# Fourier channel stage: block-diagonal products split into two 64-row matmuls over paired PSUM banks, with the ScalarE evacuation re-indexed to match

A Trainium2 kernel in raw Bass, reviewed for correctness before it was run.

## The reference

~~~python
import jax, jax.numpy as jnp
from jax import lax
import numpy as np
D_MODEL = 1024
BATCH = 1
SEQ = 512
DEPTH = 2
GRID_W = 64
CTX_LEN = 256
HEAD_DIM = 64
GROUP_W = D_MODEL // 4
A_HEADS = GROUP_W // HEAD_DIM
A_KV = A_HEADS // 2
B_HEADS = GROUP_W // HEAD_DIM
B_KV = B_HEADS // 2
F_CH = 64
F_GROUPS = GROUP_W // F_CH
R_HEADS = GROUP_W // HEAD_DIM
MIX_W = 4 * GROUP_W
Q_BLOCK = 128
WINDOW = 128
RET_CHUNK = 128
ROPE_THETA = 10000.0
FF_DIM = -(-8 * D_MODEL // (3 * 256)) * 256
ALPHA = (2.0 * DEPTH) ** 0.25
BETA = (8.0 * DEPTH) ** -0.25
NORM_EPS = 1e-6
NEG_INF = -1e30
F32 = jnp.float32
SPLITS = (A_HEADS * HEAD_DIM, A_KV * HEAD_DIM, A_KV * HEAD_DIM,
          B_HEADS * HEAD_DIM, B_KV * HEAD_DIM, B_KV * HEAD_DIM,
          F_GROUPS * F_CH,
          GROUP_W, GROUP_W, GROUP_W, GROUP_W)
SPLIT_IDX = tuple(int(i) for i in np.cumsum(SPLITS)[:-1])
IN_W = sum(SPLITS)
kernel_name = 'hybrid_parallel_group_dit_block'
def layer_norm(x, w=None, b=None):
    xf = x.astype(F32)
    mu = jnp.mean(xf, -1, keepdims=True)
    var = jnp.mean(jnp.square(xf - mu), -1, keepdims=True)
    y = (xf - mu) * lax.rsqrt(var + NORM_EPS)
    if w is not None:
        y = y * w.astype(F32) + b.astype(F32)
    return y.astype(x.dtype)
def rms_norm(x, w):
    xf = x.astype(F32)
    y = xf * lax.rsqrt(jnp.mean(jnp.square(xf), -1, keepdims=True) + NORM_EPS) * w.astype(F32)
    return y.astype(x.dtype)
def modulate(x, shift, scale):
    return layer_norm(x) * (1.0 + scale) + shift
def post_norm(x, y, w, b):
    return layer_norm(ALPHA * x + y, w, b)
def heads(t):
    return t.reshape(t.shape[:-1] + (t.shape[-1] // HEAD_DIM, HEAD_DIM))
def group_q(q, n_kv):
    return q.reshape(q.shape[:2] + (n_kv, q.shape[2] // n_kv, q.shape[3]))
def rope_tables(pos, n_freq):
    inv = ROPE_THETA ** (-jnp.arange(n_freq, dtype=F32) / n_freq)
    ang = pos[:, None] * inv[None, :]
    return jnp.cos(ang), jnp.sin(ang)
def rotate(x, cos, sin):
    f = cos.shape[-1]
    c = cos[None, :, None, :].astype(x.dtype)
    s = sin[None, :, None, :].astype(x.dtype)
    x1, x2 = x[..., :f], x[..., f:]
    return jnp.concatenate([x1 * c - x2 * s, x2 * c + x1 * s], -1)
def rope_2d(x, tab):
    cos_r, sin_r, cos_c, sin_c = tab
    h = x.shape[-1] // 2
    return jnp.concatenate([rotate(x[..., :h], cos_r, sin_r), rotate(x[..., h:], cos_c, sin_c)], -1)
def gqa_attend(q, k, v, sink):
    s = jnp.einsum('bqkgd,bskd->bkgqs', q, k).astype(F32) * (q.shape[-1] ** -0.5)
    if sink is not None:
        snk = jnp.broadcast_to(sink.astype(F32)[None, :, :, None, None], s.shape[:-1] + (1,))
        p = jax.nn.softmax(jnp.concatenate([s, snk], -1), axis=-1)[..., :-1]
    else:
        p = jax.nn.softmax(s, axis=-1)
    o = jnp.einsum('bkgqs,bskd->bqkgd', p.astype(v.dtype), v)
    return o.reshape(o.shape[:2] + (-1,))
def global_attention(q, k, v):
    B, S, KV, G, d = q.shape
    nb = S // Q_BLOCK
    qb = jnp.moveaxis(q.reshape(B, nb, Q_BLOCK, KV, G, d), 1, 0)
    o = lax.map(lambda blk: gqa_attend(blk, k, v, None), qb)
    return jnp.moveaxis(o, 0, 1).reshape(B, S, -1)
def window_attention(q, k, v, k_c, v_c, sink):
    B, S, KV, G, d = q.shape
    nb = S // Q_BLOCK
    w3 = 3 * Q_BLOCK
    lc = k_c.shape[1]
    qb = q.reshape(B, nb, Q_BLOCK, KV, G, d)
    def band(t):
        tp = jnp.pad(t, ((0, 0), (Q_BLOCK, Q_BLOCK), (0, 0), (0, 0))).reshape(B, nb + 2, Q_BLOCK, KV, d)
        return jnp.concatenate([tp[:, :-2], tp[:, 1:-1], tp[:, 2:]], axis=2)
    kw, vw = band(k), band(v)
    scale = d ** -0.5
    s_loc = jnp.einsum('bnqkgd,bnskd->bnkgqs', qb, kw).astype(F32) * scale
    blk = jnp.arange(nb, dtype=jnp.int32)[:, None]
    qpos = blk * Q_BLOCK + jnp.arange(Q_BLOCK, dtype=jnp.int32)[None, :]
    kpos = (blk - 1) * Q_BLOCK + jnp.arange(w3, dtype=jnp.int32)[None, :]
    kp = kpos[:, None, :]
    valid = (jnp.abs(kp - qpos[:, :, None]) <= WINDOW) & (kp >= 0) & (kp < S)
    s_loc = jnp.where(valid[None, :, None, None], s_loc, NEG_INF)
    s_ctx = jnp.einsum('bnqkgd,bskd->bnkgqs', qb, k_c).astype(F32) * scale
    s_snk = jnp.broadcast_to(sink.astype(F32)[None, None, :, :, None, None], s_loc.shape[:-1] + (1,))
    p = jax.nn.softmax(jnp.concatenate([s_loc, s_ctx, s_snk], -1), axis=-1)
    p_loc = p[..., :w3].astype(v.dtype)
    p_ctx = p[..., w3:w3 + lc].astype(v.dtype)
    o = (jnp.einsum('bnkgqs,bnskd->bnqkgd', p_loc, vw)
         + jnp.einsum('bnkgqs,bskd->bnqkgd', p_ctx, v_c))
    return o.reshape(B, S, -1)
def fourier_mix(u, f_mix):
    B, L, _ = u.shape
    ug = u.astype(F32).reshape(B, L, F_GROUPS, F_CH)
    z = jnp.fft.fft2(ug, axes=(1, 3), norm='ortho').real.astype(u.dtype)
    return jnp.einsum('blgc,gce->blge', z, f_mix).reshape(B, L, -1)
def retention_scan(q, k, v, log_g, state0):
    Bn, L, H, _ = q.shape
    n = L // RET_CHUNK
    def chunks(t):
        return t.reshape(Bn, n, RET_CHUNK, H, t.shape[-1]).transpose(1, 0, 3, 2, 4)
    idx = jnp.arange(RET_CHUNK, dtype=F32)
    diff = idx[:, None] - idx[None, :]
    decay_in = jnp.where(diff >= 0, jnp.exp(log_g[:, None, None] * jnp.maximum(diff, 0.0)), 0.0)
    xi = jnp.exp(log_g[:, None] * (idx + 1.0))[None, :, :, None]
    zeta = jnp.exp(log_g[:, None] * (RET_CHUNK - 1.0 - idx))[None, :, :, None]
    g_chunk = jnp.exp(log_g * RET_CHUNK)[None, :, None, None]
    def step(state, blk):
        qi, ki, vi = blk
        inner = jnp.einsum('bhqd,bhsd->bhqs', qi, ki) * decay_in
        o = jnp.einsum('bhqs,bhsv->bhqv', inner, vi) + jnp.einsum('bhqd,bhdv->bhqv', qi, state) * xi
        state = state * g_chunk + jnp.einsum('bhsd,bhsv->bhdv', ki * zeta, vi)
        return state, o
    state, o = lax.scan(step, state0, (chunks(q), chunks(k), chunks(v)))
    return o.transpose(1, 0, 3, 2, 4).reshape(Bn, L, H, v.shape[-1]), state
def retention_state(k, v, log_g):
    L = k.shape[1]
    w = jnp.exp(log_g[:, None] * (L - 1.0 - jnp.arange(L, dtype=F32))[None, :])
    return jnp.einsum('blhd,blhv,hl->bhdv', k, v, w)
def bidir_retention(ql, kl, vl, qc, kc, vc, log_g, need_ctx):
    Bn, _, H, dk = ql.shape
    zeros = jnp.zeros((Bn, H, dk, vl.shape[-1]), F32)
    o_l = 0.0
    o_c = 0.0
    for direction in range(2):
        f = (lambda t: t[:, ::-1]) if direction == 1 else (lambda t: t)
        lg = log_g[direction]
        if need_ctx:
            oc, s_ctx = retention_scan(f(qc), f(kc), f(vc), lg, zeros)
            o_c = o_c + f(oc)
        else:
            s_ctx = retention_state(f(kc), f(vc), lg)
        ol, _ = retention_scan(f(ql), f(kl), f(vl), lg, s_ctx)
        o_l = o_l + f(ol)
    return o_l, (o_c if need_ctx else None)
def retention_out(o, g, gn_w):
    mu = jnp.mean(o, -1, keepdims=True)
    var = jnp.mean(jnp.square(o - mu), -1, keepdims=True)
    on = ((o - mu) * lax.rsqrt(var + NORM_EPS)).reshape(o.shape[:2] + (-1,)) * gn_w.astype(F32)
    return (jax.nn.silu(g.astype(F32)) * on).astype(g.dtype)
def swiglu(h, w_gu, w_dn):
    g, u = jnp.split(h @ w_gu, 2, axis=-1)
    return (jax.nn.silu(g) * u) @ w_dn
def mixer(hl, hc, w_in, a_qn, a_kn, b_sink, f_mix, r_decay, r_gn, w_out, grid_tab, seq_tab, need_ctx):
    pl = jnp.split(hl @ w_in, SPLIT_IDX, axis=-1)
    pc = jnp.split(hc @ w_in, SPLIT_IDX, axis=-1)
    qa = rope_2d(rms_norm(heads(pl[0]), a_qn), grid_tab)
    ka = rope_2d(rms_norm(heads(pl[1]), a_kn), grid_tab)
    ka_c = rms_norm(heads(pc[1]), a_kn)
    va, va_c = heads(pl[2]), heads(pc[2])
    a_l = global_attention(group_q(qa, A_KV), jnp.concatenate([ka, ka_c], 1), jnp.concatenate([va, va_c], 1))
    sink = b_sink.reshape(B_KV, B_HEADS // B_KV)
    qb = rope_2d(heads(pl[3]), grid_tab)
    kb = rope_2d(heads(pl[4]), grid_tab)
    kb_c, vb, vb_c = heads(pc[4]), heads(pl[5]), heads(pc[5])
    b_l = window_attention(group_q(qb, B_KV), kb, vb, kb_c, vb_c, sink)
    f_l = fourier_mix(pl[6], f_mix)
    log_g = jax.nn.log_sigmoid(r_decay.astype(F32))
    cos_t, sin_t = seq_tab
    kscale = HEAD_DIM ** -0.5
    qr = rotate(heads(pl[7]), cos_t, sin_t).astype(F32)
    kr = rotate(heads(pl[8]), cos_t, sin_t).astype(F32) * kscale
    o_l, o_c = bidir_retention(qr, kr, heads(pl[9]).astype(F32),
                               heads(pc[7]).astype(F32), heads(pc[8]).astype(F32) * kscale,
                               heads(pc[9]).astype(F32), log_g, need_ctx)
    r_l = retention_out(o_l, pl[10], r_gn)
    y_l = jnp.concatenate([a_l, b_l, f_l, r_l], -1) @ w_out
    if not need_ctx:
        return y_l, None
    a_c = gqa_attend(group_q(rms_norm(heads(pc[0]), a_qn), A_KV), ka_c, va_c, None)
    b_c = gqa_attend(group_q(heads(pc[3]), B_KV), kb_c, vb_c, sink)
    f_c = fourier_mix(pc[6], f_mix)
    r_c = retention_out(o_c, pc[10], r_gn)
    y_c = jnp.concatenate([a_c, b_c, f_c, r_c], -1) @ w_out
    return y_l, y_c
def setup_inputs(seed: int = 0) -> dict:
    key = jax.random.key(seed)
    ks = jax.random.split(key, 20)
    D = D_MODEL
    def nrm(k, shape, s):
        return jax.random.normal(k, shape, F32) * s
    gamma0 = 1.0 - 2.0 ** (-5.0 - jnp.arange(R_HEADS, dtype=F32))
    decay_logit = jnp.log(gamma0 / (1.0 - gamma0))
    return {
        'x': nrm(ks[0], (BATCH, SEQ, D), 1.0),
        'c': nrm(ks[1], (BATCH, D), 1.0),
        'ctx': nrm(ks[2], (BATCH, CTX_LEN, D), 1.0),
        'c_ctx': nrm(ks[3], (D,), 1.0),
        'w_mod': nrm(ks[4], (DEPTH, D, 6 * D), 0.5 * D ** -0.5),
        'b_mod': nrm(ks[5], (DEPTH, 6 * D), 0.02),
        'w_in': nrm(ks[6], (DEPTH, D, IN_W), D ** -0.5),
        'a_q_norm': 1.0 + nrm(ks[7], (DEPTH, HEAD_DIM), 0.02),
        'a_k_norm': 1.0 + nrm(ks[8], (DEPTH, HEAD_DIM), 0.02),
        'b_sink': nrm(ks[9], (DEPTH, B_HEADS), 0.5),
        'f_mix': nrm(ks[10], (DEPTH, F_GROUPS, F_CH, F_CH), F_CH ** -0.5),
        'r_decay': decay_logit[None, None, :] + nrm(ks[11], (DEPTH, 2, R_HEADS), 0.05),
        'r_gn_w': 1.0 + nrm(ks[12], (DEPTH, GROUP_W), 0.02),
        'w_out': nrm(ks[13], (DEPTH, MIX_W, D), BETA * MIX_W ** -0.5),
        'ln1_w': 1.0 + nrm(ks[14], (DEPTH, D), 0.02),
        'ln1_b': nrm(ks[15], (DEPTH, D), 0.02),
        'w_gate_up': nrm(ks[16], (DEPTH, D, 2 * FF_DIM), D ** -0.5),
        'w_down': nrm(ks[17], (DEPTH, FF_DIM, D), BETA * FF_DIM ** -0.5),
        'ln2_w': 1.0 + nrm(ks[18], (DEPTH, D), 0.02),
        'ln2_b': nrm(ks[19], (DEPTH, D), 0.02),
    }
def reference(x, c, ctx, c_ctx, w_mod, b_mod, w_in, a_q_norm, a_k_norm, b_sink, f_mix, r_decay,
              r_gn_w, w_out, ln1_w, ln1_b, w_gate_up, w_down, ln2_w, ln2_b):
    S = x.shape[1]
    rows = S // GRID_W
    t = jnp.arange(rows * GRID_W, dtype=jnp.int32)
    row = (t // GRID_W).astype(F32)
    col = (t % GRID_W).astype(F32)
    axis_freq = HEAD_DIM // 4
    grid_tab = rope_tables(row, axis_freq) + rope_tables(col, axis_freq)
    seq_tab = rope_tables(t.astype(F32), HEAD_DIM // 2)
    for layer in range(DEPTH):
        need_ctx = layer < DEPTH - 1
        mod_l = jax.nn.silu(c) @ w_mod[layer] + b_mod[layer]
        sh1, sc1, g1, sh2, sc2, g2 = [m[:, None, :] for m in jnp.split(mod_l, 6, axis=-1)]
        mod_c = jax.nn.silu(c_ctx) @ w_mod[layer] + b_mod[layer]
        csh1, csc1, cg1, csh2, csc2, cg2 = jnp.split(mod_c, 6, axis=-1)
        y_l, y_c = mixer(modulate(x, sh1, sc1), modulate(ctx, csh1, csc1), w_in[layer],
                         a_q_norm[layer], a_k_norm[layer], b_sink[layer], f_mix[layer], r_decay[layer],
                         r_gn_w[layer], w_out[layer], grid_tab, seq_tab, need_ctx)
        x = post_norm(x, g1 * y_l, ln1_w[layer], ln1_b[layer])
        x = post_norm(x, g2 * swiglu(modulate(x, sh2, sc2), w_gate_up[layer], w_down[layer]),
                      ln2_w[layer], ln2_b[layer])
        if need_ctx:
            ctx = post_norm(ctx, cg1 * y_c, ln1_w[layer], ln1_b[layer])
            ctx = post_norm(ctx, cg2 * swiglu(modulate(ctx, csh2, csc2), w_gate_up[layer], w_down[layer]),
                            ln2_w[layer], ln2_b[layer])
    return x
_drawn_inputs = setup_inputs
def setup_inputs(seed=0):
    import zlib
    import numpy as np
    out = dict(_drawn_inputs(seed))
    spreads = {}
    factors = {'ctx': 3.921,
     'c_ctx': 2.954,
     'b_mod': 5.306,
     'a_q_norm': 33.922,
     'a_k_norm': 29.09,
     'b_sink': 25.64,
     'r_gn_w': 51.831}
    for name, (base, spread) in spreads.items():
        noise = np.random.default_rng([zlib.crc32(name.encode()), seed]).standard_normal(out[name].shape)
        drawn = base * np.exp(spread * noise) if base else spread * noise
        out[name] = __import__('jax').numpy.asarray(drawn.astype(out[name].dtype))
    for name, factor in factors.items():
        out[name] = (out[name] * factor).astype(out[name].dtype)
    return out
~~~

## The kernel before

This version passed the check below.

Parts that the change does not touch are left out, as marked.

~~~python
from contextlib import ExitStack
import numpy as np
import concourse.bass as bass
from concourse import mybir
ALU = mybir.AluOpType
ACT = mybir.ActivationFunctionType
F32 = mybir.dt.float32
R32 = mybir.dt.float32r
AX = mybir.AxisListType.X
P = 128
D = 1024
DEPTH = 2
CTX, SEQ = 256, 512
TOK = CTX + SEQ
NT = TOK // P
CT = CTX // P
HD = 64
FF = 2816
FC = FF // P
HALF = FC // 2
KC = D // P
GRID_W = 64
ALPHA = (2.0 * DEPTH) ** 0.25
EPS = 1e-6
NEG = -1e30
RING = 8
LAT = list(range(CT, NT))
ALL = list(range(NT))
SEGMENTS = {"win": [4] * 9, "modB": [0] * 8, "modG": [0] * 4, "wout": [4] * 4,
            "gu0": [4] * HALF, "dn0": [4, 4, 3] * 2, "gu1": [4] * HALF, "dn1": [4, 4, 3] * 2}
MOD_BLOCKS = {"modA": [0, 1, 2, 3], "modB": [6, 7, 8, 9], "modG": [4, 5], "modC": [10, 11]}
START_BLOCKS = [0, 2, 1, 3]
START_TILES = LAT + list(range(CT))
# ... lines 34 to 55 left out
FFN_MODS = {(0, 0): [(1, "modA", 0), (0, "modC", 0), (1, "modA", 1), (0, "modC", 1)],
# ... lines 57 to 72 left out
FFN_WHEN = ffn_plan()
# ... lines 74 to 106 left out
def build(nc, x, c, ctx_in, c_ctx, w_mod, b_mod, w_in, a_q_norm, a_k_norm, b_sink, f_mix, r_decay,
# ... lines 108 to 110 left out
    with stack:
# ... lines 112 to 119 left out
        X = place("resid", [P, NT, D])
        act_hi = place("act_hi", [P, KC, TOK], R32)
        HI_END = at[0]
        act_lo = place("act_lo", [P, KC, TOK], R32)
        LO_END = at[0]
        fill_acc = place("fill_acc", [P, 2, 512], offset=LO_END - 12288)
        g_mat = place("g_mat", [P, 2, 256], offset=LO_END - 4096)
        stage = place("stage", [P, 2, 2048])
        RING_AT = at[0]
        ring_hi = place("ring_hi", [P, RING, 512], R32)
        ring_lo = place("ring_lo", [P, RING, 512], R32)
        PR = at[0]
        at[0] += 62720
        BR = at[0]
# ... lines 134 to 139 left out
        gate_ret = place("gate_ret", [P, 2, TOK], offset=PR + 43008)
        u_four = place("u_four", [P, 2, TOK], offset=PR + 49152)
        post = place("post", [P, 2, 512], offset=PR + 55296)
        rope_grid = place("rope_grid", [P, 4, 2, HD], offset=PR + 60160)
# ... lines 144 to 161 left out
        four_y = place("four_y", [P, 2, TOK], offset=HI_END - 2 * TOK * 4)
        four_ab = place("four_ab", [P, NT, 512], offset=HI_END - 12288)
        chan = place("chan", [P, 2, P], offset=LO_END - 2048)
        mix_bd = place("mix_bd", [P, 2, P], offset=LO_END - 1024)
# ... lines 166 to 222 left out
        ps = stack.enter_context(nc.psum_tensor("ps", [P, 8, 512], F32))
        sems = {}
        def sem(*name):
            key = "_".join(str(n) for n in name)
            if key not in sems:
                sems[key] = stack.enter_context(nc.semaphore(key))
# ... lines 229 to 236 left out
        col_out, col_read = sem("col_out"), sem("col_read")
        gate_summed, gate_row_ready, gate_out, gate_read = (sem("gate_summed"), sem("gate_row_ready"), sem("gate_out"),
                                                            sem("gate_read"))
        fill_read = sem("fill_read")
# ... lines 241 to 243 left out
        N_CONST = 4
# ... lines 245 to 264 left out
        COL_NO = {item: n for n, item in enumerate([(0, "modA", i) for i in START_BLOCKS] + [(0, "modB", i) for i in range(4)]
# ... lines 266 to 274 left out
        GATE_NO = {(l, seg, i): 4 * l + 2 * s + i for l in range(DEPTH) for s, seg in enumerate(("modG", "modC")) for i in range(2)}
        GATE_OUT = {}
        n_out = 0
        for item in sorted(GATE_NO, key=GATE_NO.__getitem__):
            GATE_OUT[item] = n_out
            n_out += streams_of(item)
        def gates_before(m):
            return sum(streams_of(item) for item in GATE_NO if GATE_NO[item] < m)
        def gates_done(l, seg):
            return GATE_OUT[(l, seg, 1)] + streams_of((l, seg, 1))
# ... lines 285 to 322 left out
            pairs = []
            for g in "AB":
                lat, ctx = [(t, b) for t in LAT for b in range(2)], [(t, b) for t in tiles_of(l) if t < CT for b in range(2)]
                if ctx and g == "A":
                    queries = sum(([ctx[n], lat[2 * n], lat[2 * n + 1]] for n in range(4)), [])
                elif ctx:
                    queries = sum(([lat[2 * n], ctx[n], lat[2 * n + 1]] for n in range(4)), [])
                else:
                    queries = lat
                for t, b in queries:
                    if t < CT:
                        keys = [0, 1]
                    elif g == "A":
                        keys = ALL
                    else:
                        keys = [0, 1] + [k for k in (t - 1, t, t + 1) if CT <= k < NT]
                    pairs.append((g, t, b, keys))
            return pairs
        def score_banks(l, i, a):
            if i:
                return ps[:, 2 * a:2 * a + 2, :].rearrange("p b n -> p (b n)")
            if l < DEPTH - 1:
                return ps[:, 4 + a, :]
            return ps[:, 4 + 2 * a:6 + 2 * a, :].rearrange("p b n -> p (b n)")
        def probs_slot(m):
            return probs[:, m % 5, :] if m % 5 < 3 else probs_more[:, m % 5 - 3, :]
        def chunks(pair):
            return (2 * len(pair[3]) + 3) // 4
        def chunks_to(l, i, which=(0, 1, 2)):
            return sum(c in which for pair in attn_pairs(l)[:i] for c in range(chunks(pair)))
        def attn_columns(l):
            return {4 * n + 6: item for n, item in enumerate(FILL[:4])} if l == 0 else {}
        def ret_items(l):
            return [(c, lat) for c in range(2) for lat in ((True, False) if l < DEPTH - 1 else (True,))]
        def ret_tiles(lat):
            return LAT if lat else ALL[:CT]
        def ret_score_bank(l, c, lat, a):
            return (0 if lat else 2) + a if l < DEPTH - 1 else 2 + 2 * c + a
        def ret_out_bank(l, c, lat):
            return 4 + 2 * c + (not lat) if l < DEPTH - 1 else 6 * c
        def ret_out(l, c):
            return [(slice(CTX, TOK), ret_out_bank(l, c, True))] + ([(slice(0, CTX), ret_out_bank(l, c, False))] if l < DEPTH - 1 else [])
        def ab_bank(l, n):
            return (0, 6, 4, 5, 0, 6)[n] if l < DEPTH - 1 else (0, 4, 5, 6)[n]
        SCANS = ((0, 1, 2, 3, 4), (1, 0, 5, 4, 3))
        def state_sums(t):
            return ps[:, 1 + t // 2, (t % 2) * 256:(t % 2) * 256 + 256].rearrange("p (c d e) -> p c d e", c=2, d=2)
        FILL = [(0, "modB", i) for i in range(4)] + [(0, "modG", i) for i in range(2)]
        def summed_wait(e, item):
            if item in COL_NO:
                e.wait_ge(col_out, COL_NO[item] + 1)
            else:
                e.wait_ge(gate_summed, GATE_NO[item] + 1)
        def ffn_acc(half, n):
            items = FFN_MODS[half]
            return n % 3 if half == (0, 1) else 0 if items[n][1] != "modC" else 1 + items[n][2]
        def ffn_sum_chunk(half, n):
            last = max(f for f in range(HALF) for _, m, _, part in FFN_WHEN[half][f] if m == n and part == 3)
            return last + (3 if (half, n) == ((0, 0), 0) else 2)
        def ffn_units(half):
            return sum(len(f) for h in FFN_MODS if h <= half for f in FFN_WHEN[h])
        def ffn_units_to(half, n):
            return max(u for f in range(HALF) for u, m, _, _ in FFN_WHEN[half][f] if m == n) + 1
        def norm_cols(key):
            return (key[0], "modB") if key[1] == 1 else (key[0] + 1, "modA")
        def norm_tiles(key):
            return len(tiles_of(key[0]))
        def wait_low(e, key, n):
            need(e, "low_ready", key, n + 1)
        def shared_modulation(key, n):
            return n >= len(tiles_of(key[0])) - 2
        NORMS = [(l, w) for l in range(DEPTH) for w in (1, 2)]
        def signals(name, l):
            if isinstance(l, tuple):
                if name == "low_ready":
                    return 0 if l == (DEPTH - 1, 2) else len(tiles_of(l[0]))
                if name == "h_half":
                    return 0 if l == (DEPTH - 1, 2) else 2
                return len(tiles_of(l[0]))
            nt, blocks = len(tiles_of(l)), [len(block_tiles(l, b)) for b in range(4)]
            n_attn, n_ret, need_ctx = len(attn_pairs(l)), len(ret_items(l)), l < DEPTH - 1
            return {
                "win_acc": sum(blocks) - 4, "gate_silu": 2 * len(token_parts(l)), "wout_acc": 2 * (nt - 1), "dn_acc": 4 * (nt - 1),
                "pre_ready": sum(blocks), "post_ready": sum(blocks), "qk_T": sum(blocks),
                "qk_read": sum(blocks), "ssq_ready": NT, "squares": NT, "rms_sd": NT, "qkw_in": 32 if l == 0 else 48, "qkw_set": 1, "sink_set": 1,
                "scores_a_ready": n_attn, "scores_b_ready": n_attn, "neg_ready": 2 * n_attn, "probs_ready": 2 * n_attn,
# ... lines 409 to 411 left out
                "state_sums": 1, "state_set": 1, "xi_ready": 1, "q_decayed": 4, "inner_arg": 1, "inner_exp": 1, "inner_set": 1, "mix_zero": 1, "mix_in": 80, "dft_in": 16, "four_copied": 3 if need_ctx else 2, "four_ready": 1,
                "g_done": 1, "g_ready": 1, "ab_done": nt, "ab_ready": nt, "four_done": 4 if need_ctx else 2,
                "four_hi": 2, "four_lo": 2, "gn_in": 48,
                "ret_a_ready": n_ret, "ret_b_ready": n_ret, "decayed_ready": 2 * n_ret, "ret_values": n_ret,
# ... lines 416 to 424 left out
        def _(sp):
# ... lines 426 to 441 left out
            def gate_bias(l, seg, i):
                b, m = MOD_BLOCKS[seg][i], GATE_NO[(l, seg, i)]
                if m >= 2:
                    sp.wait_ge(gate_out, gates_before(m - 1))
# ... lines 446 to 475 left out
            for l, seg in ORDER:
# ... lines 477 to 480 left out
                if seg == "gu1" and l < DEPTH - 1:
                    for i in range(2):
                        gate_bias(l + 1, "modG", i)
                if seg in MOD_BLOCKS:
                    for i, b in enumerate(MOD_BLOCKS[seg]):
                        if seg == "modG":
                            gate_bias(l, seg, i)
                        for h in range(2):
# ... lines 489 to 582 left out
        def _(pe):
# ... lines 584 to 587 left out
            def keep_clock(bank, n):
                for _ in range(n):
                    nc.tensor.matmul(ps[:, bank, 0:P], ident_r[:, :], ident_r[:, :], start=True, stop=True, skip_group_check=True)
            def start_rows(n, bank):
                for h in range(2):
                    i = 2 * (n % 2) + h
                    pe.wait_ge(start_mod_in[i], 16 * (1 + n // 2))
                    for j in range(4):
                        k = 4 * h + j
                        mm = nc.tensor.matmul(ps[32 * j:32 * j + 32, bank, :], c_pairs[:, 2 * k:2 * k + 32],
                                              start_mod[i][:, j * 512:(j + 1) * 512], start=(h == 0), stop=(h == 1),
                                              skip_group_check=True)
                    mm.then_inc(sem("start_mod_used"), 1)
            def start_columns(n, bank):
                pe.wait_ge(sem("start_rows_ready"), n + 1)
                for q in range(4):
                    mm = nc.tensor.matmul(ps[:, bank, 2 * q:2 * q + 2], mod_rows[:, n % 2, q * P:(q + 1) * P], pick_row[:, :],
                                          start=True, stop=True, skip_group_check=True)
                mm.then_inc(col_out, 1)
            def start_transposes(n):
# ... lines 608 to 632 left out
            def fill_columns(n):
                pe.wait_ge(fill_read, 2 * n + 2)
                for q in range(4):
                    mm = nc.tensor.matmul(ps[:, 1, 488 + 2 * q:490 + 2 * q], fill_acc[:, n % 2, q * P:(q + 1) * P], pick_row[:, :],
                                          start=True, stop=True, skip_group_check=True)
                mm.then_inc(col_out, 1)
            def fill_gates(i):
                pe.wait_ge(fill_read, 2 * len(FILL))
                nc.tensor.matmul(ps[0:2, 4 + i, :], pick_row[:, :], fill_acc[:, i, :], start=True, stop=True).then_inc(gate_summed, 1)
            def gate_sums(item, acc, bank):
                n = streams_of(item)
# ... lines 644 to 646 left out
            def mod_gates(l, seg, bank):
                for i in range(2):
                    m, n = GATE_NO[(l, seg, i)], GATE_OUT[(l, seg, i)]
                    pe.wait_ge(gate_row_ready, m + 1)
                    pe.wait_ge(bias_row_in[m % 2], 16 * (m // 2 + 1))
                    for o in range(streams_of((l, seg, i))):
                        if n + o >= 2:
                            pe.wait_ge(gate_read, n + o - 1)
                        nc.tensor.matmul(ps[:, bank + (n + o) % 2, :], sel[:, o:o + 1].to_broadcast([3, P]), mod_row[:, m % 2, :],
                                         start=True, stop=True).then_inc(gate_out, 1)
            def transposes(key, n):
                need(pe, "xn_ready", key, n + 1)
# ... lines 659 to 748 left out
            def attention(l):
# ... lines 750 to 754 left out
                def scores(i):
# ... lines 756 to 759 left out
                    if g == "B":
                        for a in range(2):
                            h = 2 * a + b
                            nc.tensor.matmul(flat[a][:, n:n + 2], ones_r[rows[a], :].to_broadcast([HD, P]),
                                             sink_r[rows[a], h:h + 2], start=True, stop=True, skip_group_check=True)
                    runs, col = [], 0
                    for k in keys:
# ... lines 767 to 772 left out
                    for c0, k0, m in runs:
                        edge = g == "B" and t >= CT
                        masks = [(kk, 0 if kk < t else 1) for kk in range(k0, k0 + m) if edge and kk >= CT and kk != t]
                        for a in range(2):
                            last[a] = nc.tensor.matmul(flat[a][:, c0:c0 + m * P], qk[rows[a], b, t * P:(t + 1) * P],
                                                       qk[rows[a], 2, k0 * P:(k0 + m) * P],
                                                       start=True, stop=not masks, skip_group_check=True)
                        for a in range(2):
                            for j, (kk, which) in enumerate(masks):
                                o = c0 + (kk - k0) * P
                                last[a] = nc.tensor.matmul(flat[a][:, o:o + P], ident_r[:, :], mask_r[:, which, :],
                                                           start=False, stop=(j == len(masks) - 1), skip_group_check=True)
                    last[0].then_inc(sem("scores_a_ready"), 1)
                    last[1].then_inc(sem("scores_b_ready"), 1)
# ... lines 787 to 800 left out
                def values(i):
# ... lines 802 to 813 left out
                    for j, k in enumerate(keys):
                        for a in range(2):
                            mm = nc.tensor.matmul(ps[rows[a], 7, 0:P], v_attn[g][:, k, rows[a]],
                                                  probs_T[i % 2][:, (a * n + j) * P:(a * n + j + 1) * P],
                                                  start=(j == 0), stop=(j == n - 1), skip_group_check=True)
                    mm.then_inc(sem("values_done"), 1)
                columns = attn_columns(l)
# ... lines 821 to 829 left out
                    if s in columns:
                        fill_columns(FILL.index(columns[s]))
                    if s < total:
                        scores(s)
                    if s == 1 and l < DEPTH - 1:
                        keep_clock(6, 28)
                    if 2 <= s < total + 2:
                        transpose_probs(s - 2)
                    if s == 2 and l < DEPTH - 1:
                        keep_clock(6, 18)
                    if s == total:
                        channel_mix(l)
                        key_values(l)
                    if s >= 3:
                        values(s - 3)
            def key_values(l):
                need(pe, "v_decayed", l, NT)
                for t in ALL:
                    d0, d1 = 1 if t == SCANS[1][2] else 0, 1 if t == LAT[0] else 2
                    for c in range(2):
                        for a in range(2):
                            h, half = 2 * c + a, slice(a * HD, (a + 1) * HD)
                            mm = nc.tensor.matmul(state_sums(t)[half, c, d0:d1, :], k_tok[:, NT - 1 - t, h * HD:(h + 1) * HD],
                                                  v_decay[:, t, h, d0:d1, :], start=True, stop=True, skip_group_check=True)
                mm.then_inc(sem("state_sums"), 1)
            def channel_mix(l):
                need(pe, "mix_in", l, 80)
                for ch in range(2):
                    for w in range(2):
                        mm = nc.tensor.matmul(ps[:, 0, ch * 256 + w * P:ch * 256 + (w + 1) * P], chan[:, w, :], mix_bd[:, ch, :],
                                              start=True, stop=True, skip_group_check=True)
                mm.then_inc(sem("g_done"), 1)
            def fourier(l):
                need_ctx = l < DEPTH - 1
                tiles = tiles_of(l)
                if l == 0:
                    for i in range(2):
                        fill_gates(i)
                need(pe, "g_ready", l, 1)
                if attn_columns(l):
                    pe.wait_ge(col_read, COL_NO[FILL[3]] + 1)
                for n, t in enumerate(tiles):
                    if l == 0 and 2 <= n < 4:
                        pe.wait_ge(gate_row_ready, GATE_NO[(0, "modG", n - 2)] + 1)
                    if n >= 4:
                        need(pe, "ab_ready", l, n - 3)
                    for ch in range(2):
                        mm = nc.tensor.matmul(ps[:, ab_bank(l, n), ch * 256:(ch + 1) * 256], u_four[:, ch, t * P:(t + 1) * P],
                                              g_mat[:, ch, :], start=True, stop=True)
                    mm.then_inc(sem("ab_done"), 1)
                need(pe, "ab_ready", l, len(tiles))
                need(pe, "state_set", l, 1)
                retention_scores(l, 0)
                if l == DEPTH - 1:
                    retention_scores(l, 1)
                need(pe, "dft_in", l, 16)
                need(pe, "o_lo", l, len(attn_pairs(l)))
                if need_ctx:
                    for ch in range(2):
                        for w in range(2):
                            dst = slice(ch * 256 + 129 * w, ch * 256 + 129 + 127 * w)
                            src = slice(258, SEQ, 2) if w else slice(0, 257, 2)
                            for t in range(CT):
                                o = ch * 256 + w * P
                                mm = nc.tensor.matmul(ps[:, 5, dst], four_ab[:, t, o:o + P], dft[:, t, src],
                                                      start=(t == 0), stop=(t == CT - 1), skip_group_check=True)
                        mm.then_inc(sem("four_done"), 1)
                for ch in range(2):
                    for w in range(2):
                        cols, o = slice(257 * w, 257 + 255 * w), ch * 256 + w * P
                        for t in range(4):
                            mm = nc.tensor.matmul(ps[:, 6 + ch, cols], four_ab[:, CT + t, o:o + P], dft[:, t, cols],
                                                  start=(t == 0), stop=(t == 3), skip_group_check=True)
                    mm.then_inc(sem("four_done"), 1)
            def centred(l, c):
                need(pe, "o_ret_ready", l, c + 1)
                need(pe, "gn_in", l, 48)
                for cols, bank in ret_out(l, c):
                    mm = nc.tensor.matmul(ps[:, bank, 0:cols.stop - cols.start], centre[:, 0, :], o_ret[:, c, cols],
                                          start=True, stop=True)
                mm.then_inc(sem("gn_centred"), 1)
            def spread(l, c):
                need(pe, "gn_x_read", l, c + 1)
                for cols, bank in ret_out(l, c):
                    mm = nc.tensor.matmul(ps[:, bank, 0:cols.stop - cols.start], centre[:, 1, :], gn_sq[c][:, cols],
                                          start=True, stop=True)
                mm.then_inc(sem("gn_var"), 1)
            def retention_scores(l, c):
                for i, (c_, lat) in enumerate(ret_items(l)):
                    if c_ != c:
                        continue
                    if c and l < DEPTH - 1:
                        need(pe, "decayed_ready", l, 2 * (i - 1))
                    for n, t in enumerate(ret_tiles(lat)):
                        cols = slice(t * P, (t + 1) * P)
                        for a in range(2):
                            half = slice(a * HD, (a + 1) * HD)
                            mm = nc.tensor.matmul(ps[:, ret_score_bank(l, c, lat, a), n * P:(n + 1) * P], k_ret[half, c, cols],
                                                  q_ret[half, c, cols], start=True, stop=True, skip_group_check=True)
                            if t == ret_tiles(lat)[-1]:
                                mm.then_inc(sem("ret_b_ready" if a else "ret_a_ready"), 1)
            def retention(l):
                half = [slice(0, HD), slice(HD, P)]
                def outputs(i):
# ... lines 934 to 941 left out
                    for n, t in enumerate(ret_tiles(lat)):
                        cols = slice(n * P, (n + 1) * P)
                        steps = [SCANS[d].index(t) if t in SCANS[d] else 5 for d in range(2)]
                        for d in range(2):
                            for a in range(2):
                                if steps[d] > 0:
                                    nc.tensor.matmul(ps[half[a], bank, cols], state[half[a], d, c, steps[d] - 1, :],
                                                     q_decay[half[a], d, c, t * P:(t + 1) * P], start=(d == 0 or steps[0] == 0),
                                                     stop=False, skip_group_check=True)
                        for a in range(2):
                            h = 2 * c + a
                            mm = nc.tensor.matmul(ps[half[a], bank, cols], v_ret[:, t, h * HD:(h + 1) * HD],
                                                  decayed[c][:, a, cols] if lat else decayed_ctx[:, a, cols],
                                                  start=False, stop=True, skip_group_check=True)
                    mm.then_inc(sem("ret_values"), 1)
                if l < DEPTH - 1:
# ... lines 958 to 968 left out
            def mix_out(l):
# ... lines 970 to 977 left out
                for j in range(8):
# ... lines 979 to 1001 left out
                    elif j == 4:
                        need(pe, "gn_sd_ready", l, 2)
                        mod_gates(l, "modG", 6)
                last_pass(l, key, tiles, "wout", 1, g, 8, lambda j, s: (act_hi[:, j, s], act_lo[:, j, s]), None)
            def last_pass(l, key, tiles, seg, p, g, m, left, ready):
# ... lines 1007 to 1087 left out
            def down(l, fh):
# ... lines 1089 to 1091 left out
                def sums():
                    for n, item in enumerate(FFN_MODS[(l, fh)]):
                        if item in GATE_NO:
                            pe.wait_ge(ffn_mod_used, ffn_units_to((l, fh), n))
                            gate_sums(item, mod_acc_ffn[:, ffn_acc((l, fh), n), :, :], 6 + item[2])
# ... lines 1097 to 1105 left out
                for dh in range(2):
# ... lines 1107 to 1132 left out
                    for j in range(max(by_tile, 1), 3 if p == 3 else HALF):
                        if p == 0 and j == 2:
                            pe.wait_ge(gate_row_ready, GATE_NO[(l, "modC", 1)] + 1)
                            mod_gates(l, "modC", 6)
                        arrived(p, j)
# ... lines 1138 to 1177 left out
        def _(act):
            a = nc.scalar
            def gate_rows(item, bank):
                m = GATE_NO[item]
                if m >= 2:
                    act.wait_ge(gate_out, gates_before(m - 1))
                act.wait_ge(gate_summed, m + 1)
                a.activation(mod_row[0:2, m % 2, :], ps[0:2, bank, :], ACT.Copy).then_inc(gate_row_ready, 1)
            def mod_gates(l, seg, bank):
                for i, b in enumerate(MOD_BLOCKS[seg]):
# ... lines 1188 to 1237 left out
            def project(l):
                tp = [0]
                def read_T(b, n, t):
# ... lines 1241 to 1250 left out
                    elif b == 2:
                        a.activation(u_four[:, :, s], src[:, 0:2, :], ACT.Copy)
                        ins = a.activation(q_ret[:, :, s], src[:, 2:4, :], ACT.Copy)
                    else:
# ... lines 1255 to 1303 left out
            def attention(l):
# ... lines 1305 to 1346 left out
                        r = slice((g % 2) * HD, (g % 2) * HD + HD)
                        act.dma_start(mix_bd[r, g // 2, r], f_mix[l, g]).then_inc(sem("mix_in"), 16)
                    if 9 <= s < 11:
                        c = s - 9
                        act.dma_start(gn_w[:, c:c + 1], r_gn_w[l, c * P:(c + 1) * P].rearrange("(p o) -> p o", o=1)).then_inc(sem("gn_in"), 16)
                    if s == 6:
                        need(act, "pos_in", l, 16)
                        act.wait_ge(sem("lg_set"), 1)
                        for d in range(2):
                            a.activation(zeta[:, :, d], lg[:, l, d, :], ACT.Exp, scale=pos[:, 256 + d:257 + d])
                        a.activation(chunk_decay[:, :], lg_half[:, l, :, :].rearrange("p d c -> p (d c)"), ACT.Exp,
                                     scale=float(P)).then_inc(sem("zeta_ready"), 1)
                for s in range(total + 3):
                    loads(s)
                    if s == total // 2 + 4:
                        need(act, "values_done", l, total // 2)
                        act.dma_start(dft[:, :, :], tab["dft"]).then_inc(sem("dft_in"), 16)
                    if 2 <= s < total + 2:
                        read_T(s - 2, 0)
                    if s < total:
                        probabilities(s, 0)
                        probabilities(s, 1)
                    if 2 <= s < total + 2 and chunks(pairs[s - 2]) > 2:
                        read_T(s - 2, 2)
                    if s >= 3:
                        out_hi(s - 3)
                    if s == total + 1:
                        need(act, "g_done", l, 1)
                        a.activation(g_mat[:, :, :], ps[:, 0, :].rearrange("p (c n) -> p c n", c=2), ACT.Copy).then_inc(sem("g_ready"), 1)
                        for d in range(2):
                            for c in range(2):
                                ins = a.activation(xi[:, d, c, :], pos[:, d * P:(d + 1) * P], ACT.Exp, scale=lg_half[:, l, d, c:c + 1])
                        ins.then_inc(sem("xi_ready"), 1)
            def fourier(l):
                need_ctx = l < DEPTH - 1
                tiles = tiles_of(l)
                need(act, "values_done", l, len(attn_pairs(l)))
                if l == 0:
                    for i in range(2):
                        gate_rows((0, "modG", i), 4 + i)
                for n, t in enumerate(tiles):
                    need(act, "ab_done", l, n + 1)
                    a.activation(four_ab[:, t, :], ps[:, ab_bank(l, n), :], ACT.Copy,
                                 scale=1.0 if t >= CT else (SEQ / CTX) ** 0.5).then_inc(sem("ab_ready"), 1)
                need(act, "o_hi", l, len(attn_pairs(l)))
                need(act, "o_lo", l, len(attn_pairs(l)))
                act.dma_start(centre[:, :, :], tab["centre"]).then_inc(sem("gn_in"), 16)
                need(act, "inner_arg", l, 1)
                a.activation(inner[:, :, :], inner[:, :, :], ACT.Exp).then_inc(sem("inner_exp"), 1)
                if need_ctx:
                    need(act, "four_done", l, 2)
                    a.activation(four_eo[:, :, 0:CTX], ps[:, 5, :].rearrange("p (c n) -> p c n", c=2), ACT.Copy).then_inc(sem("four_copied"), 1)
                for ch in range(2):
                    need(act, "four_done", l, ch + (3 if need_ctx else 1))
                    a.activation(four_eo[:, ch, CTX:TOK], ps[:, 6 + ch, :], ACT.Copy).then_inc(sem("four_copied"), 1)
                need(act, "four_ready", l, 1)
                live = slice(0 if need_ctx else CTX, TOK)
                for ch in range(2):
                    a.activation(act_hi[:, 4 + ch, live], four_y[:, ch, live], ACT.Copy).then_inc(sem("four_hi"), 1)
            def group_norm(l):
                items = ret_items(l)
                live = slice(0 if l < DEPTH - 1 else CTX, TOK)
                def parts(c):
                    return ret_out(l, c)
                def out_copy(c):
                    need(act, "ret_values", l, len(items) // 2 * (c + 1))
                    for cols, bank in parts(c):
                        ins = a.activation(o_ret[:, c, cols], ps[:, bank, 0:cols.stop - cols.start], ACT.Copy, scale=0.125)
                    ins.then_inc(sem("o_ret_ready"), 1)
                def squares(c):
                    need(act, "gn_centred", l, c + 1)
                    for cols, bank in parts(c):
                        a.activation(gn_sq[c][:, cols], ps[:, bank, 0:cols.stop - cols.start], ACT.Square)
                        ins = a.activation(gn_x[c][:, cols], ps[:, bank, 0:cols.stop - cols.start], ACT.Copy)
                    ins.then_inc(sem("gn_x_read"), 1)
                def deviations(c):
                    need(act, "gn_var", l, c + 1)
                    for cols, bank in parts(c):
                        ins = a.activation(gn_sd[c][:, cols], ps[:, bank, 0:cols.stop - cols.start], ACT.Sqrt, bias=eps[:, :])
                    ins.then_inc(sem("gn_sd_ready"), 1)
                def out_hi(c):
                    need(act, "y_ready", l, c + 1)
                    a.activation(act_hi[:, 6 + c, live], gn_x[c][:, live], ACT.Copy).then_inc(sem("y_hi"), 1)
                out_copy(0)
                squares(0)
# ... lines 1432 to 1435 left out
                deviations(1)
                mod_gates(l, "modG", 6)
                out_hi(1)
            def load_layer(l):
# ... lines 1440 to 1549 left out
            for l in range(DEPTH):
# ... lines 1551 to 1568 left out
                if l < DEPTH - 1:
                    for i in range(2):
                        gate_rows((l + 1, "modG", i), 6 + i)
                    load_layer(l + 1)
                down_hi(l, 1)
                norm_steps((l, 2), tiles)
        @block.vector
        def _(dve):
# ... lines 1577 to 1776 left out
            def attention(l):
                pairs = attn_pairs(l)
                total = len(pairs)
                def maximum(i, a):
# ... lines 1781 to 1784 left out
                    m = 2 * (i % 2) + a
                    v.tensor_reduce(negmax[:, m:m + 1], flat[:, 0:n], AX, ALU.max, negate=True).then_inc(sem("neg_ready"), 1)
                def read_T(i):
                    n = min(8, 2 * len(pairs[i][3])) - 4
# ... lines 1789 to 1798 left out
                def out_low(i):
                    g, t, b, _ = pairs[i]
                    ch, c = 2 * "AB".index(g) + b, slice(t * P, (t + 1) * P)
                    need(dve, "o_hi", l, i + 1)
                    low(act_lo[:, ch, c], ps[:, 7, 0:P], act_hi[:, ch, c]).then_inc(sem("o_lo"), 1)
                dve.wait_ge(ring_used, win_last_slot(l, 4) + 1)
                done(v.memset(mix_bd[:, :, :], 0.0), "mix_zero")
# ... lines 1806 to 1844 left out
            def fourier_unfold(l):
# ... lines 1846 to 1852 left out
                done(ins, "four_ready")
            def fourier_low(l, ch):
                need(dve, "four_hi", l, ch + 1)
                c = slice(0 if l < DEPTH - 1 else CTX, TOK)
                done(low(act_lo[:, 4 + ch, c], four_y[:, ch, c], act_hi[:, 4 + ch, c]), "four_lo")
            def retention(l):
# ... lines 1859 to 1883 left out
                if l < DEPTH - 1:
                    decays(1)
                    dve.wait_ge(gate_summed, GATE_NO[(l, "modG", 1)] + 1)
                if l == DEPTH - 1:
                    decays(1)
# ... lines 1889 to 1992 left out
            for l in range(DEPTH):
# ... lines 1994 to 1998 left out
                retention(l)
                dve.wait_ge(gate_read, gates_done(l, "modG"))
                last = SLOT0[(l, "wout")] + 7
                for n, t in enumerate(tiles):
# ... lines 2003 to 2011 left out
                up_half(l, 0)
                dve.wait_ge(gate_summed, GATE_NO[(l, "modC", 1)] + 1)
                down_low(l, 0)
                up_half(l, 1)
                if l < DEPTH - 1:
                    dve.wait_ge(gate_summed, GATE_NO[(l + 1, "modG", 1)] + 1)
                down_low(l, 1)
                if l < DEPTH - 1:
                    prepare(l + 1)
                norm_steps((l, 2), tiles, first_2)
_INS = ["x", "c", "ctx", "c_ctx", "w_mod", "b_mod", "w_in", "a_q_norm", "a_k_norm", "b_sink", "f_mix", "r_decay",
        "r_gn_w", "w_out", "ln1_w", "ln1_b", "w_gate_up", "w_down", "ln2_w", "ln2_b"]
_OUTS = [((1, SEQ, D), "float32")]
def kernel(**inputs):
# ... lines 2026 to 2031 left out
    for name in _INS:
        a = _np.ascontiguousarray(inputs[name])
        arrays[f"in_{name}_dram"] = a
        args.append(nc.dram_tensor(f"in_{name}_dram", a.shape, _mybir.dt.from_np(a.dtype), kind="ExternalInput").ap())
    for i, (shape, dtype) in enumerate(_OUTS):
        dt = _mybir.dt.from_np(_np.dtype(dtype))
        args.append(nc.dram_tensor(f"out_{i}_dram", shape, dt, kind="ExternalOutput").ap())
# ... lines 2039 to 2043 left out
~~~

## The change

The stage that multiplies each token tile of `u_four` by the block-diagonal `g_mat` stops streaming the zero blocks. Each 128-row product becomes two 64-row products, one per group, which sit in different row groups of the array and can run side by side into two PSUM banks. A pair of token tiles shares one bank pair, with 256 columns each. ScalarE gathers both banks in one strided copy and restores the old column order in `four_ab`.

~~~diff
--- before.py
+++ after.py
@@ -361,10 +361,10 @@
         def ret_out_bank(l, c, lat):
             return 4 + 2 * c + (not lat) if l < DEPTH - 1 else 6 * c
         def ret_out(l, c):
             return [(slice(CTX, TOK), ret_out_bank(l, c, True))] + ([(slice(0, CTX), ret_out_bank(l, c, False))] if l < DEPTH - 1 else [])
-        def ab_bank(l, n):
-            return (0, 6, 4, 5, 0, 6)[n] if l < DEPTH - 1 else (0, 4, 5, 6)[n]
+        def ab_banks(l, n):
+            return ((0, 6), (4, 5), (0, 6))[n // 2] if l < DEPTH - 1 else ((0, 4), (5, 6))[n // 2]
         SCANS = ((0, 1, 2, 3, 4), (1, 0, 5, 4, 3))
         def state_sums(t):
             return ps[:, 1 + t // 2, (t % 2) * 256:(t % 2) * 256 + 256].rearrange("p (c d e) -> p c d e", c=2, d=2)
         FILL = [(0, "modB", i) for i in range(4)] + [(0, "modG", i) for i in range(2)]
@@ -868,15 +868,19 @@
                 need(pe, "g_ready", l, 1)
                 if attn_columns(l):
                     pe.wait_ge(col_read, COL_NO[FILL[3]] + 1)
                 for n, t in enumerate(tiles):
-                    if l == 0 and 2 <= n < 4:
-                        pe.wait_ge(gate_row_ready, GATE_NO[(0, "modG", n - 2)] + 1)
-                    if n >= 4:
-                        need(pe, "ab_ready", l, n - 3)
+                    if l == 0 and n == 2:
+                        pe.wait_ge(gate_row_ready, GATE_NO[(0, "modG", 1)] + 1)
+                    if n == 4:
+                        need(pe, "ab_ready", l, 2)
                     for ch in range(2):
-                        mm = nc.tensor.matmul(ps[:, ab_bank(l, n), ch * 256:(ch + 1) * 256], u_four[:, ch, t * P:(t + 1) * P],
-                                              g_mat[:, ch, :], start=True, stop=True)
+                        g = g_mat[:, ch, :].rearrange("p (w n) -> p w n", w=2)
+                        for a, bank in enumerate(ab_banks(l, n)):
+                            half, o = slice(a * HD, (a + 1) * HD), (n % 2) * 256 + ch * P
+                            mm = nc.tensor.matmul(ps[:, bank, o:o + P].rearrange("p (w n) -> p w n", w=2),
+                                                  u_four[half, ch, t * P:(t + 1) * P], g[half, :, half],
+                                                  start=True, stop=True, skip_group_check=True)
                     mm.then_inc(sem("ab_done"), 1)
                 need(pe, "ab_ready", l, len(tiles))
                 need(pe, "state_set", l, 1)
                 retention_scores(l, 0)
@@ -1385,9 +1389,11 @@
                     for i in range(2):
                         gate_rows((0, "modG", i), 4 + i)
                 for n, t in enumerate(tiles):
                     need(act, "ab_done", l, n + 1)
-                    a.activation(four_ab[:, t, :], ps[:, ab_bank(l, n), :], ACT.Copy,
+                    b0, b1 = ab_banks(l, n)
+                    a.activation(four_ab[:, t, :].rearrange("p (c a n) -> p a c n", c=4, a=2),
+                                 ps[:, b0:b1 + 1:b1 - b0, (n % 2) * 256:(n % 2) * 256 + 256].rearrange("p a (c n) -> p a c n", c=4), ACT.Copy,
                                  scale=1.0 if t >= CT else (SEQ / CTX) ** 0.5).then_inc(sem("ab_ready"), 1)
                 need(act, "o_hi", l, len(attn_pairs(l)))
                 need(act, "o_lo", l, len(attn_pairs(l)))
                 act.dma_start(centre[:, :, :], tab["centre"]).then_inc(sem("gn_in"), 16)
~~~

## The check

The check is the build for the chip, then a run in the instruction-level simulator with its race detector on. The run must end, and the outputs must be finite and agree with the reference within bounds. The ways it can end:

A. it passes
B. a data race: two accesses to the same memory (SBUF, PSUM or DRAM) that nothing orders, a PSUM bank conflict among them
C. a semaphore race: a wait that different increments can meet, or an increment or clear that is not ordered with a wait and can change what the wait sees
D. deadlock or hang: instructions wait on each other for ever, whether the build finds the cycle, the simulator stops, or the run times out
E. NaN or inf turns up in an output or on the way
F. wrong values: finite, but they differ from the reference by more than the check allows
G. a read of memory that was never written or still holds another tile's data, or an access out of bounds
H. the build refuses the kernel: no space, an operand or instruction that the hardware rules do not allow, or a check of the builder such as low-precision accumulation
I. the chip stops the program with an error

## The review, before the run

**Layout and values.** The old result column was `ch*256 + w*128 + a*64 + n'`. The new product puts it in bank `ab_banks(l, n)[a]` at `(n%2)*256 + ch*128 + w*64 + n'`. The copy reads `p a (c n) -> p a c n` with c = 2·ch + w. It writes through `p (c a n) -> p a c n`, which is c·128 + a·64 + n', so the two agree. The dropped blocks are zero provided `chan` is block diagonal. `mix_bd` is zeroed and filled only on its diagonal blocks, and 64-channel groups require the same of `chan`.

**Shapes and build.** The stationary operand is [64,128]. The moving operand `g[half, :, half]` is [64,2,64], and the output is [128,2,64] inside one bank. `retention_scores` already uses 64-row operands, and `key_values` already uses three-dimensional moving and output patterns. The slices `0:7:6`, `4:6:1`, `0:5:4` and `5:7:1` each select exactly two banks. The copy needs three free dimensions. No problem found.

**Two row groups at once.** Row half 0 always writes the first bank of the pair and half 1 the second. Concurrent row tiles therefore do not meet in one bank.

**Written bits.** Every product is `start=True, stop=True`, so nothing accumulates. A later start in the bank clears bits and leaves the data. `channel_mix` already packs four such products into bank 0.

**Reuse across pairs, layer 0.**
- Tiles 0 and 1 use banks 0 and 6. Bank 0 is covered by `need(pe, "g_ready", l, 1)`. Bank 6 had no further wait in the old loop either.
- Tiles 2 and 3 use banks 4 and 5 after `gate_row_ready` reaches the modG 1 count. That covers modG 0 too, because ScalarE runs `gate_rows` in order.
- Tiles 4 and 5 return to banks 0 and 6 after `need(pe, "ab_ready", l, 2)`, so both earlier reads are finished.

Layer 1 uses banks 0, 4, 5 and 6 once each, as before.

**Counts.** `ab_done` and `ab_ready` still rise once per tile, 6 and 4 times in the two layers. ScalarE waits for n+1. The wait at n == 4 needs two reads of tiles already signalled, so no cycle forms.

**Inside one pair.** This place deserves the least trust. Before the change each tile in flight had its own bank, and a bank was rewritten only after the matching `ab_ready`.

Now tile 0 occupies columns 0:256 of banks 0 and 6, and tile 1 occupies columns 256:512 of the same two banks. PE finishes tile 0 with `mm.then_inc(sem("ab_done"), 1)` and goes straight on to tile 1, since no wait applies at n == 1.

ScalarE is released by `need(act, "ab_done", l, n + 1)` and reads `ps[:, b0:b1+1:b1-b0, 0:256]`. That read covers all 128 partitions of both banks, while PE may be writing the same two banks on all four quadrants. The addresses are disjoint, but the bank and quadrants are the same.

The Trainium skill's PSUM page treats that as a collision between a TensorE write and a ScalarE read, disjoint columns included. It says to guard by bank × quadrant rather than by address.

No other semaphore closes this. The first PE wait on `ab_ready` is at n == 4, and `gate_row_ready` at n == 2 comes after tile 1 has been issued. Tiles 2/3 in banks 4/5 and 4/5 in banks 0/6 repeat the pattern. So do layer 1's pairs (0,4) and (5,6).

The visible code elsewhere keeps this separation. `retention_scores` gives each signalled group its own bank, and bank 5 of the context transform is read only after both `four_done` increments. A safe form would signal `ab_done` after both tiles of a pair, or make odd tiles wait for the preceding `ab_ready`.

The remaining doubt is whether the detector judges PSUM by bank or only by bytes. By bytes alone this version would pass.

Chances: A 20%, B 70%, C 1%, D 1%, E 1%, F 3%, G 1%, H 2%, I 1%.

Forecast: B

## The result

The version failed with a data race.

~~~text
PsumBankConflict: PSUM bank conflict (core 0): Activation READ(ps) and the earlier PE WRITE(ps) both use PSUM bank 0, partitions 0-31, and nothing orders them: the earlier instruction is PE instruction #1595 and engine Activation is only synchronized with PE instructions through #1592. Two engines may not access one 2048-byte PSUM bank within the same 32-partition quadrant at the same time, reads included and whether or not their bytes overlap (here partitions 0-127 on PE and 0-127 on Activation): the bank is one single-ported RAM per partition and the hardware does not arbitrate. On trn2 the NEFF runs to completion and NRT reports TRAINIUM_NC_ERROR_TYPE_PSUM_COLLISION (NRT_EXEC_COMPLETED_WITH_ERR, code 1004), a colliding read can return corrupted data and a colliding Activation or DVE write is mostly dropped; measured for every pairing of a PE write, an Activation read or write and a DVE read or write in one block, clean across quadrants and across banks. Order the two with a semaphore wait, or put them on different banks. (neuron-cc's scheduler fences such pairs, in a pass concourse does not run; Tile serializes the accesses to each PSUM bank.)
Prior Instruction I-4160 :  PE Matmult out=[dt.float32@ps_set+384:[[4096, 128], [1, 128]]] in=[dt.float32@g_mat_53_set+256:[[512, 64], [128, 2], [1, 64]], dt.float32@u_four_65_set+896:[[1536, 64], [1, 128]]] start_tensor_calc=True stop_tensor_calc=True tile_size=(64, 128) tile_position=(0, 0) 
Current Instruction I-12636 : ACT Activation wait:S[ab_done]>=1 out=[dt.float32@four_ab_89_set:[[3072, 128], [64, 2], [128, 4], [1, 64]]] in=[dt.float32@ps_set:[[4096, 128], [3072, 2], [1, 256]], 0, 1.4142135623730951, 0] func=ActivationFunctionType.Copy  update:S[ab_ready]++1
~~~

## The repair

A later version passed the same check. Against the failing version:

~~~diff
--- before.py
+++ after.py
@@ -1382,24 +1382,24 @@
                                 ins = a.activation(xi[:, d, c, :], pos[:, d * P:(d + 1) * P], ACT.Exp, scale=lg_half[:, l, d, c:c + 1])
                         ins.then_inc(sem("xi_ready"), 1)
             def fourier(l):
                 need_ctx = l < DEPTH - 1
                 tiles = tiles_of(l)
                 need(act, "values_done", l, len(attn_pairs(l)))
                 if l == 0:
                     for i in range(2):
                         gate_rows((0, "modG", i), 4 + i)
-                for n, t in enumerate(tiles):
-                    need(act, "ab_done", l, n + 1)
-                    b0, b1 = ab_banks(l, n)
-                    a.activation(four_ab[:, t, :].rearrange("p (c a n) -> p a c n", c=4, a=2),
-                                 ps[:, b0:b1 + 1:b1 - b0, (n % 2) * 256:(n % 2) * 256 + 256].rearrange("p a (c n) -> p a c n", c=4), ACT.Copy,
-                                 scale=1.0 if t >= CT else (SEQ / CTX) ** 0.5).then_inc(sem("ab_ready"), 1)
+                for n, t in enumerate(tiles[::2]):
+                    need(act, "ab_done", l, 2 * n + 2)
+                    b0, b1 = ab_banks(l, 2 * n)
+                    a.activation(four_ab[:, t:t + 2, :].rearrange("p t (c a n) -> p a (t c) n", c=4, a=2),
+                                 ps[:, b0:b1 + 1:b1 - b0, :].rearrange("p a (c n) -> p a c n", c=8), ACT.Copy,
+                                 scale=1.0 if t >= CT else (SEQ / CTX) ** 0.5).then_inc(sem("ab_ready"), 2)
                 need(act, "o_hi", l, len(attn_pairs(l)))
                 need(act, "o_lo", l, len(attn_pairs(l)))
                 act.dma_start(centre[:, :, :], tab["centre"]).then_inc(sem("gn_in"), 16)
                 need(act, "inner_arg", l, 1)
                 a.activation(inner[:, :, :], inner[:, :, :], ACT.Exp).then_inc(sem("inner_exp"), 1)
                 if need_ctx:
                     need(act, "four_done", l, 2)
                     a.activation(four_eo[:, :, 0:CTX], ps[:, 5, :].rearrange("p (c n) -> p c n", c=2), ACT.Copy).then_inc(sem("four_copied"), 1)
                 for ch in range(2):
~~~

## Why

**The fault.** The change puts two token tiles in one pair of banks but keeps one `ab_done` signal and one ScalarE read per tile. The lines that clash are `for a, bank in enumerate(ab_banks(l, n))` with `(n % 2) * 256 + ch * P` on PE, and `need(act, "ab_done", l, n + 1)` on ScalarE. Before the change, neighbouring tiles had different banks, so a per-tile signal was enough.

**The reported pair.**
- The ScalarE instruction carries `wait:S[ab_done]>=1`, writes `four_ab` at offset 0 and scales by 1.414…, which is (512/256)^0.5. It is therefore the read for n = 0 in layer 0, tile 0. Its input steps 3072 = 6·512 elements, so it reads columns 0:256 of banks 0 and 6.
- The PE instruction writes `ps` at 384. Its `u_four` offset is 896 = 768 + 128, hence ch = 1 and t = 1. Its `g_mat` offset is 256, hence ch = 1, and its position (0, 0) is half a = 0. From `o`, 256 + 128 = 384. It is tile 1, n = 1, third of that tile's four matmuls.

**Order of events.** Each tile issues four matmuls, and only the last raises `ab_done`. ScalarE is known to follow PE through #1592, and the conflicting write is #1595, three later. That fits #1592 as tile 0's last matmul and #1595 as the third of tile 1.

At n = 1 PE meets no wait: the `gate_row_ready` wait is at n == 2 and the `ab_ready` wait at n == 4. So PE may write columns 256:512 of bank 0 while ScalarE reads columns 0:256. The bytes differ, but the bank and all four quadrants are the same.

The report names one such pair. By the same lines, the reads for n = 2 and n = 4 in layer 0, and n = 0 and n = 2 in layer 1, are equally unordered. Odd tiles' reads come after both tiles of the pair, while PE's next tile in the loop uses other banks.

**The repair.** `need(act, "ab_done", l, 2 * n + 2)` with `tiles[::2]` is what removes the race: in this loop ScalarE reads a tile pair's banks only after all eight of that pair's matmuls.

The other direction was already ordered. PE goes from (0, 6) to (4, 5) while ScalarE reads (0, 6), and returns to (0, 6) only after `need(pe, "ab_ready", l, 2)`.

`then_inc(sem("ab_ready"), 2)` adds no ordering that the failing version lacked. It keeps PE's unchanged waits true now that one read serves two tiles: 3·2 = 6 in layer 0 and 2·2 = 4 in layer 1, matching `"ab_ready": nt`. The first increment brings the count to 2, exactly what n == 4 asks.

The wider access pattern, `c=8` in and `(t c)` out, carries both tiles in one copy. It preserves the layout, because column c·64 with c = 4·parity + c' maps to tile t + parity. One scale serves each pair, since the pair boundary falls at CT = 2.

This is a cure, not a silencing: the accesses are now ordered by a completion semaphore. Keeping one read per tile and only raising the even tiles' wait to n + 2 should order the same accesses (not run).

**Not settled.** Nothing shown says whether the values of the failing version would have agreed, or how long the two accesses would overlap in time. The repaired version passed with the same PE code, which supports the new matmul layout. The time cost of waiting for the second tile is not shown.

## On a chip

Yes, wherever the two accesses overlap in time: the Trainium skill's PSUM page measured a TensorE write against a ScalarE read in one bank and quadrant, at disjoint columns too, as ending in status 1004 and mostly returning wrong data to the reader. The tool message gives the same status and says that a colliding read can return corrupted data. No chip run of this kernel is shown, so whether the overlap occurs here on a given run is an inference from PE going straight on to tile 1.

## The review in hindsight

The review forecast B and named the very pair the tool reported: tile 0's ScalarE read against tile 1's PE writes in bank 0. The deciding step was to ask what holds PE at n == 1 after `mm.then_inc(sem("ab_done"), 1)`, and to find that the nearest waits sit at n == 2 and n == 4. It then judged the overlap by bank and quadrant, although it had shown that the columns were disjoint.

It also closed the layout, counts and bank reuse correctly, and the repair left those PE lines alone. Its suggestion to "signal `ab_done` after both tiles of a pair" orders the same accesses as the repair, which instead moved the wait on ScalarE. The doubt it kept, whether the detector works by bytes, is answered by the message: it works by bank and quadrant.

## What to carry to other kernels

When a change packs two producer steps into one PSUM bank, check that the reader's wait covers every step packed into that bank, or that the producer waits for the read before the next step. A wait that covers only the first step can let the reader in while the next step is writing that bank. Disjoint columns do not help: PSUM accesses by different engines must be ordered per 2 KiB bank and 32-partition quadrant. If the reader then takes a whole group at once, scale its own increment so that the producer's waits keep their meaning.
